# A change to a kernel

A Trainium2 kernel in Tile for eight cores. Each change is traced through the code before it is run; then its result is given, and at the end why.

## The inputs

From the reference program:

~~~python
D_MODEL = 1024
BATCH = 1
SEQ = 2048
DEPTH = 1
HEAD_DIM = 64
ATTN_WIDTH = 3 * D_MODEL // 4
N_ATTN_HEADS = ATTN_WIDTH // HEAD_DIM
CONV_WIDTH = D_MODEL - ATTN_WIDTH
MIX_WIDTH = ATTN_WIDTH + CONV_WIDTH
IN_WIDTH = 4 * ATTN_WIDTH + 4 * CONV_WIDTH
CONV_K = 3
DILATED_PATTERNS = ((128, 1), (512, 4), (2048, 16))
BLOCK = 128
ROPE_THETA = 10000.0
NORM_EPS = 1e-6
kernel_name = "hybrid_dilated_attn_shortconv_layer"
_drawn_inputs = setup_float32
def setup_float32(seed: int = 0) -> dict:
    key = jax.random.key(0)
    ks = jax.random.split(key, 6)
    x = jax.random.normal(ks[0], (BATCH, SEQ, D_MODEL), jnp.float32)
    norm_pre_g = 1.0 + 0.01 * jax.random.normal(ks[1], (D_MODEL,), jnp.float32)
    w_in = jax.random.normal(ks[2], (D_MODEL, IN_WIDTH), jnp.float32) * D_MODEL ** -0.5
    conv_w = jax.random.normal(ks[3], (CONV_K, CONV_WIDTH), jnp.float32) * CONV_K ** -0.5
    w_out = jax.random.normal(ks[4], (MIX_WIDTH, D_MODEL), jnp.float32) * MIX_WIDTH ** -0.5
    norm_post_g = 1.0 + 0.01 * jax.random.normal(ks[5], (D_MODEL,), jnp.float32)
    return {"x": x, "norm_pre_g": norm_pre_g, "w_in": w_in, "conv_w": conv_w,
            "w_out": w_out, "norm_post_g": norm_post_g}
def setup_float32(seed=0):
    import zlib
    import numpy as np
    out = dict(_drawn_inputs(seed))
    spreads = {}
    factors = {'norm_pre_g': 3.561, 'norm_post_g': 7.66}
    for name, (base, spread) in spreads.items():
        noise = np.random.default_rng([zlib.crc32(name.encode()), seed]).standard_normal(out[name].shape)
        drawn = base * np.exp(spread * noise) if base else spread * noise
        out[name] = __import__('jax').numpy.asarray(drawn.astype(out[name].dtype))
    for name, factor in factors.items():
        out[name] = (out[name] * factor).astype(out[name].dtype)
    return out
def setup_inputs():
    return {k: jnp.asarray(v).astype(jnp.bfloat16) for k, v in setup_float32(0).items()}
~~~

## The kernel

This version passes the check below.

~~~python
import numpy as np
import ml_dtypes
from concourse import mybir
import concourse.bass as bass
BF = mybir.dt.bfloat16
F32 = mybir.dt.float32
ACTF = mybir.ActivationFunctionType
ALU = mybir.AluOpType
NPBF = ml_dtypes.bfloat16
SHIFT = 24.0
LO, HI = float(NPBF(np.exp(-70.0))), float(NPBF(np.exp(70.0)))
def input_shard_spec():
    return {}
def _consts():
    pos = np.arange(2048, dtype=np.float64)
    inv = 10000.0 ** (-np.arange(32, dtype=np.float64) * 2.0 / 64)
    ang = inv[:, None] * pos[None, :]
    cos = np.tile(np.cos(ang), (4, 1))
    s = np.sin(ang)
    sin = np.concatenate([-s, s, -s, s], 0)
    cs = np.stack([cos, sin], 1).astype(NPBF)
    perm = np.zeros((128, 128))
    for p in range(128):
        perm[p ^ 32, p] = 1.0
    ident = np.eye(128)
    sq = np.stack([ident, perm], 1).astype(NPBF)
    k = np.arange(128)[:, None]
    mb = np.zeros((2, 128, 192))
    for par in range(2):
        a, i = np.divmod(np.arange(64), 32)
        q = 64 * a + 32 * par + i
        R, c = np.divmod(np.arange(64), 8)
        j4 = 16 * R + 8 * par + c
        R, c = np.divmod(np.arange(16), 2)
        j16 = 4 * R + 2 * par + c
        mb[par, :, 0:64] = k <= q[None]
        mb[par, :, 64:128] = k <= j4[None]
        for t in range(4):
            mb[par, :, 128 + 16 * t:144 + 16 * t] = k <= 32 * t + j16[None]
    mbp = np.zeros((2, 128, 128))
    for par in range(2):
        a, i = np.divmod(np.arange(64), 32)
        q = 64 * a + 32 * par + i
        R, c = np.divmod(np.arange(64), 8)
        j4 = 16 * R + 8 * par + c
        mbp[par, :, 0:64] = k >= q[None]
        mbp[par, :, 64:128] = k >= j4[None]
    qa = np.arange(128)[None]
    ma = np.broadcast_to(np.concatenate([k <= qa, k >= qa], 1)[None], (2, 128, 256))
    maskb = np.concatenate([mb, mbp, ma], 2).astype(NPBF)
    sel = np.zeros((8, 14, 128))
    for i in range(6):
        sel[i, i, 0:64] = 0.5
        if i >= 4:
            sel[i + 2, i, 64:128] = 0.5
    for i in range(4):
        for p in range(2):
            sel[2 * i + p, 6 + 2 * i + p, 64:128] = 0.5
    pair = (np.arange(128)[:, None] % 64 == np.arange(128)[None] % 64).astype(np.float32)
    hm = np.ones((8, 8), np.float32)
    hm[0, 0:2] = 0.0
    return cs, sq, maskb, sel.astype(NPBF), pair, hm
def _exact_consts():
    ang = np.arange(2048, dtype=np.float64)[:, None] * (10000.0 ** (-np.arange(32, dtype=np.float64) * 2.0 / 64))[None]
    c, s = np.cos(ang), np.sin(ang)
    rp = np.concatenate([c, c, -s, s], 1).astype(np.float32)
    qi = np.arange(128)[:, None]
    kj = np.arange(256)[None]
    ok = (qi + 128 - kj >= 0) & (qi + 128 - kj <= 128)
    mk = np.stack([ok, ok & (kj >= 128)], 0)
    return rp, np.where(mk, 0.0, -1e30).astype(np.float32), np.eye(128).astype(NPBF)
def exact_path(tc, ins, out):
    nc = tc.nc
    x = ins["x"][0]
    rp_d, mk_d, id_d = [nc.inline_tensor(a, name=f"ecst{i}") for i, a in enumerate(_exact_consts())]
    qkv = nc.dram_tensor("e_qkv", [2048, 2304], BF)
    gz = nc.dram_tensor("e_gz", [2048, 1280], F32)
    uz = nc.dram_tensor("e_uz", [2050, 256], F32)
    num = nc.dram_tensor("e_num", [3, 2048, 768], F32)
    md = nc.dram_tensor("e_md", [3, 2048, 24], F32)
    with tc.sbuf_pool(name="ec", bufs=1) as ec:
        idn = ec.tile([128, 128], BF, name="e_idn")
        nc.sync.dma_start(out=idn[:], in_=id_d[:, :])
        g8 = ec.tile([128, 1024], BF, name="e_g")
        nc.sync.dma_start(out=g8[:], in_=ins["norm_pre_g"].rearrange("(o d) -> o d", o=1).broadcast_to([128, 1024]))
        gp = ec.tile([128, 1024], BF, name="e_gp")
        nc.sync.dma_start(out=gp[:], in_=ins["norm_post_g"].rearrange("(o d) -> o d", o=1).broadcast_to([128, 1024]))
        cw = ec.tile([128, 3, 256], BF, name="e_cw")
        for j in range(3):
            nc.sync.dma_start(out=cw[:, j, :], in_=ins["conv_w"][j:j + 1, :].broadcast_to([128, 256]))
        mh = ec.tile([128, 1], F32, name="e_mh")
        nc.vector.memset(mh[:], -0.5)
        zr = ec.tile([2, 256], F32, name="e_zr")
        nc.vector.memset(zr[:], 0.0)
        nc.sync.dma_start(out=uz[0:2, :], in_=zr[:])
        def rms(wkp, xt):
            sq = wkp.tile([128, 1024], F32, name="e_sq")
            ss = wkp.tile([128, 1], F32, name="e_ss")
            nc.scalar.activation(sq[:], xt, ACTF.Square, accum_out=ss[:])
            nc.vector.tensor_scalar(ss[:], ss[:], 1.0 / 1024, 1e-6, op0=ALU.mult, op1=ALU.add)
            nc.gpsimd.tensor_tensor(ss[:], ss[:], mh[:], op=ALU.pow)
            return ss
        def silu(wkp, z, n, name):
            th = wkp.tile([128, n], F32, name=name)
            nc.scalar.activation(th[:], z, ACTF.Tanh, scale=0.5)
            nc.vector.tensor_scalar(th[:], th[:], 0.5, 0.5, op0=ALU.mult, op1=ALU.add)
            nc.vector.tensor_tensor(th[:], th[:], z, op=ALU.mult)
            return th
        with tc.sbuf_pool(name="e1", bufs=1) as e1, tc.psum_pool(name="ep1", bufs=2) as ep:
            wi = e1.tile([128, 8, 4096], BF, name="e_wi")
            nc.sync.dma_start(out=wi[:], in_=ins["w_in"].rearrange("(k p) e -> p k e", p=128))
            with tc.For_i(0, 16, 1) as i:
                r0 = i * 128
                xt = e1.tile([128, 1024], BF, name="e_x")
                nc.sync.dma_start(out=xt[:], in_=x[bass.ds(r0, 128), :])
                rp = e1.tile([128, 4, 32], F32, name="e_rp")
                nc.sync.dma_start(out=rp[:], in_=rp_d[bass.ds(r0, 128), :].rearrange("p (a f) -> p a f", a=4))
                rs = rms(e1, xt[:])
                h = e1.tile([128, 1024], BF, name="e_h")
                nc.vector.scalar_tensor_tensor(h[:], xt[:], rs[:], g8[:], op0=ALU.mult, op1=ALU.mult)
                hT = e1.tile([128, 8, 128], BF, name="e_hT")
                for k in range(8):
                    tp = ep.tile([128, 128], BF, name="e_tp")
                    nc.tensor.transpose(tp[:], h[:, 128 * k:128 * k + 128], idn[:])
                    nc.vector.tensor_copy(hT[:, k, :], tp[:])
                z = e1.tile([128, 4096], F32, name="e_z")
                for e in range(8):
                    ps = ep.tile([128, 512], F32, name="e_ps")
                    for k in range(8):
                        nc.tensor.matmul(ps[:], hT[:, k, :], wi[:, k, 512 * e:512 * e + 512], start=(k == 0), stop=(k == 7))
                    nc.scalar.activation(z[:, 512 * e:512 * e + 512], ps[:], ACTF.Copy)
                ro = e1.tile([128, 2304], BF, name="e_ro")
                zv = z[:, 0:1536].rearrange("p (h a f) -> p h a f", a=2, f=32)
                t1 = e1.tile([128, 24, 2, 32], F32, name="e_t1")
                t2 = e1.tile([128, 24, 2, 32], F32, name="e_t2")
                nc.vector.tensor_tensor(t1[:], zv, rp[:, 0:2, :].unsqueeze(1).to_broadcast([128, 24, 2, 32]), op=ALU.mult)
                for a in range(2):
                    nc.vector.tensor_tensor(t2[:, :, a, :], zv[:, :, 1 - a, :], rp[:, 2 + a, :].unsqueeze(1).to_broadcast([128, 24, 32]), op=ALU.mult)
                nc.vector.tensor_tensor(ro[:, 0:1536], t1[:].rearrange("p h a f -> p (h a f)"), t2[:].rearrange("p h a f -> p (h a f)"), op=ALU.add)
                nc.scalar.activation(ro[:, 1536:2304], z[:, 1536:2304], ACTF.Copy)
                nc.sync.dma_start(out=qkv[bass.ds(r0, 128), :], in_=ro[:])
                go = e1.tile([128, 1280], F32, name="e_go")
                nc.vector.tensor_copy(go[:, 0:768], silu(e1, z[:, 2304:3072], 768, "e_s1")[:])
                nc.vector.tensor_tensor(go[:, 768:1024], silu(e1, z[:, 3840:4096], 256, "e_s2")[:], z[:, 3328:3584], op=ALU.mult)
                nc.vector.memset(go[:, 1024:1280], 0.0)
                nc.sync.dma_start(out=gz[bass.ds(r0, 128), :], in_=go[:])
                u = e1.tile([128, 256], F32, name="e_u")
                nc.vector.tensor_tensor(u[:], z[:, 3072:3328], z[:, 3584:3840], op=ALU.mult)
                nc.sync.dma_start(out=uz[bass.ds(r0 + 2, 128), :], in_=u[:])
        for pi, d in enumerate((1, 4, 16)):
            with tc.sbuf_pool(name=f"e2_{d}", bufs=1) as e2, tc.psum_pool(name=f"ep2_{d}", bufs=2) as ep:
                nb = 16 // d
                with tc.For_i(0, 16, 1) as u:
                    res = u // nb
                    blk = u % nb
                    fst = (nb - blk) // nb
                    def rows(t, s, c0, c1):
                        return t[bass.ds(s, 128, d), c0:c1]
                    mk = e2.tile([128, 256], F32, name="e_mk")
                    nc.sync.dma_start(out=mk[:], in_=mk_d[bass.ds(fst, 1), :, :].rearrange("o p f -> p (o f)"))
                    cur = nc.s_assert_within(blk * (128 * d) + res, 0, 2047 - 127 * d, skip_runtime_bounds_check_because="blk < 16 // d and res < d")
                    prv = nc.s_assert_within((blk - 1 + fst) * (128 * d) + res, 0, 2047 - 127 * d, skip_runtime_bounds_check_because="the first block is its own predecessor")
                    qc = e2.tile([128, 2304], BF, name="e_qc")
                    nc.sync.dma_start(out=qc[:], in_=rows(qkv, cur, 0, 2304))
                    kp = e2.tile([128, 1536], BF, name="e_kp")
                    nc.sync.dma_start(out=kp[:], in_=rows(qkv, prv, 768, 2304))
                    nm = e2.tile([128, 768], F32, name="e_nm")
                    mo = e2.tile([128, 24], F32, name="e_mo")
                    for h2 in range(6):
                        tp = ep.tile([128, 3, 128], BF, name="e_tq")
                        for j, src in enumerate((qc[:, 128 * h2:128 * h2 + 128], kp[:, 128 * h2:128 * h2 + 128], qc[:, 768 + 128 * h2:896 + 128 * h2])):
                            nc.tensor.transpose(tp[:, j, :], src, idn[:])
                        qk = e2.tile([128, 3, 128], BF, name="e_qk")
                        nc.vector.tensor_copy(qk[:], tp[:])
                        for hh in range(2):
                            hd = 2 * h2 + hh
                            pr = slice(64 * hh, 64 * hh + 64)
                            sp_ = ep.tile([128, 256], F32, name="e_sp")
                            nc.tensor.matmul(sp_[:], qk[pr, 0, :], qk[pr, 1:3, :].rearrange("p a k -> p (a k)"), start=True, stop=True)
                            s = e2.tile([128, 256], F32, name="e_s")
                            nc.vector.scalar_tensor_tensor(s[:], sp_[:], 0.125, mk[:], op0=ALU.mult, op1=ALU.add)
                            nc.vector.reduce_max(mo[:, hd:hd + 1], s[:], axis=mybir.AxisListType.X)
                            ng = e2.tile([128, 1], F32, name="e_ng")
                            nc.vector.tensor_scalar(ng[:], mo[:, hd:hd + 1], -1.0, None, op0=ALU.mult)
                            p = e2.tile([128, 256], BF, name="e_p")
                            nc.scalar.activation(p[:], s[:], ACTF.Exp, bias=ng[:], accum_out=mo[:, 12 + hd:13 + hd])
                            pt = ep.tile([128, 2, 128], BF, name="e_pt")
                            for j in range(2):
                                nc.tensor.transpose(pt[:, j, :], p[:, 128 * j:128 * j + 128], idn[:])
                            pT = e2.tile([128, 2, 128], BF, name="e_pT")
                            nc.vector.tensor_copy(pT[:], pt[:])
                            op_ = ep.tile([128, 64], F32, name="e_op")
                            nc.tensor.matmul(op_[:], pT[:, 0, :], kp[:, 768 + 64 * hd:832 + 64 * hd], start=True, stop=False)
                            nc.tensor.matmul(op_[:], pT[:, 1, :], qc[:, 1536 + 64 * hd:1600 + 64 * hd], start=False, stop=True)
                            nc.vector.tensor_copy(nm[:, 64 * hd:64 * hd + 64], op_[:])
                    nc.sync.dma_start(out=rows(num[pi], cur, 0, 768), in_=nm[:])
                    nc.sync.dma_start(out=rows(md[pi], cur, 0, 24), in_=mo[:])
        with tc.sbuf_pool(name="e3", bufs=1) as e3, tc.psum_pool(name="ep3", bufs=2) as ep:
            wo = e3.tile([128, 8, 1024], BF, name="e_wo")
            nc.sync.dma_start(out=wo[:], in_=ins["w_out"].rearrange("(k p) d -> p k d", p=128))
            with tc.For_i(0, 16, 1) as i:
                r0 = i * 128
                nm = e3.tile([128, 3, 768], F32, name="e_nm3")
                mo = e3.tile([128, 3, 24], F32, name="e_mo3")
                for pi in range(3):
                    nc.sync.dma_start(out=nm[:, pi, :], in_=num[pi, bass.ds(r0, 128), :])
                    nc.sync.dma_start(out=mo[:, pi, :], in_=md[pi, bass.ds(r0, 128), :])
                go = e3.tile([128, 1280], F32, name="e_go3")
                nc.sync.dma_start(out=go[:], in_=gz[bass.ds(r0, 128), :])
                us = e3.tile([128, 3, 256], F32, name="e_us")
                for j in range(3):
                    nc.sync.dma_start(out=us[:, j, :], in_=uz[bass.ds(r0 + j, 128), :])
                xt = e3.tile([128, 1024], BF, name="e_x3")
                nc.sync.dma_start(out=xt[:], in_=x[bass.ds(r0, 128), :])
                mx = e3.tile([128, 12], F32, name="e_mx")
                nc.vector.tensor_tensor(mx[:], mo[:, 0, 0:12], mo[:, 1, 0:12], op=ALU.max)
                nc.vector.tensor_tensor(mx[:], mx[:], mo[:, 2, 0:12], op=ALU.max)
                w = e3.tile([128, 3, 12], F32, name="e_w")
                D = e3.tile([128, 12], F32, name="e_D")
                t = e3.tile([128, 12], F32, name="e_t")
                for pi in range(3):
                    nc.vector.tensor_tensor(w[:, pi, :], mo[:, pi, 0:12], mx[:], op=ALU.subtract)
                    nc.scalar.activation(w[:, pi, :], w[:, pi, :], ACTF.Exp)
                    if pi == 0:
                        nc.vector.tensor_tensor(D[:], w[:, 0, :], mo[:, 0, 12:24], op=ALU.mult)
                    else:
                        nc.vector.tensor_tensor(t[:], w[:, pi, :], mo[:, pi, 12:24], op=ALU.mult)
                        nc.vector.tensor_tensor(D[:], D[:], t[:], op=ALU.add)
                nc.vector.reciprocal(D[:], D[:])
                o = e3.tile([128, 12, 64], F32, name="e_o")
                for pi in range(3):
                    nc.vector.tensor_tensor(w[:, pi, :], w[:, pi, :], D[:], op=ALU.mult)
                    nv = nm[:, pi, :].rearrange("p (h e) -> p h e", h=12)
                    nc.vector.tensor_tensor(nv, nv, w[:, pi, :].unsqueeze(2).to_broadcast([128, 12, 64]), op=ALU.mult)
                    if pi == 1:
                        nc.vector.tensor_tensor(o[:], nm[:, 0, :].rearrange("p (h e) -> p h e", h=12), nv, op=ALU.add)
                    if pi == 2:
                        nc.vector.tensor_tensor(o[:], o[:], nv, op=ALU.add)
                mix = e3.tile([128, 1024], BF, name="e_mix")
                nc.vector.tensor_tensor(mix[:, 0:768], o[:].rearrange("p h e -> p (h e)"), go[:, 0:768], op=ALU.mult)
                for j in range(3):
                    nc.vector.tensor_tensor(us[:, j, :], us[:, j, :], cw[:, j, :], op=ALU.mult)
                    if j:
                        nc.vector.tensor_tensor(us[:, 0, :], us[:, 0, :], us[:, j, :], op=ALU.add)
                nc.vector.tensor_tensor(mix[:, 768:1024], us[:, 0, :], go[:, 768:1024], op=ALU.mult)
                mT = e3.tile([128, 8, 128], BF, name="e_mT")
                for k in range(8):
                    tp = ep.tile([128, 128], BF, name="e_tp3")
                    nc.tensor.transpose(tp[:], mix[:, 128 * k:128 * k + 128], idn[:])
                    nc.vector.tensor_copy(mT[:, k, :], tp[:])
                y = e3.tile([128, 1024], F32, name="e_y")
                for hf in range(2):
                    ps = ep.tile([128, 512], F32, name="e_ps3")
                    for k in range(8):
                        nc.tensor.matmul(ps[:], mT[:, k, :], wo[:, k, 512 * hf:512 * hf + 512], start=(k == 0), stop=(k == 7))
                    nc.scalar.activation(y[:, 512 * hf:512 * hf + 512], ps[:], ACTF.Copy)
                rs = rms(e3, y[:])
                nc.vector.scalar_tensor_tensor(y[:], y[:], rs[:], gp[:], op0=ALU.mult, op1=ALU.mult)
                ot = e3.tile([128, 1024], BF, name="e_ot")
                nc.vector.tensor_tensor(ot[:], y[:], xt[:], op=ALU.add)
                nc.sync.dma_start(out=out[bass.ds(r0, 128), :], in_=ot[:])
def kernel(tc, ins, outs):
    nc = tc.nc
    out = outs[0][0]
    with tc.sbuf_pool(name="fl", bufs=1) as fl:
        bsum = fl.tile([1, 1], F32, name="bsum")
        bint = fl.tile([1, 1], mybir.dt.int32, name="bint")
        main_path(tc, ins, out, bsum, bint)
        bad = nc.values_load(bint[:], min_val=0, max_val=1)
        with tc.If(bad != 0):
            exact_path(tc, ins, out)
def main_path(tc, ins, out, bsum, bint):
    nc = tc.nc
    x = ins["x"][0]
    w_in, w_out, conv_w = ins["w_in"], ins["w_out"], ins["conv_w"]
    cs_d, sq_d, mb_d, sel_d, pair_d, hm_d = [
        nc.inline_tensor(a, name=f"cst{i}") for i, a in enumerate(_consts())
    ]
    pid = nc.sync.partition_id()
    pidg = nc.gpsimd.partition_id()
    pidv = nc.vector.partition_id()
    parv = (pidv % 2) * 32
    with (
        tc.sbuf_pool(name="sb", bufs=1) as sb,
        tc.sbuf_pool(name="wk", bufs=2) as wk,
        tc.sbuf_pool(name="pp", bufs=4) as pp,
        tc.sbuf_pool(name="w1", bufs=1) as w1,
        tc.psum_pool(name="pm", bufs=2) as pm,
        tc.psum_pool(name="pst", bufs=4) as pst,
        tc.psum_pool(name="po", bufs=1) as po,
    ):
        xo = sb.tile([128, 2, 1024], BF, name="xo")
        for a in range(2):
            nc.sync.dma_start(
                out=xo[:, a, :],
                in_=x.rearrange("(t n) d -> t n d", t=4)[2 * a:2 * a + 2, bass.ds(pid * 64, 64), :])
        xh = sb.tile([8, 1024], BF, name="xh")
        hm = sb.tile([8, 1], F32, name="hm")
        cs = sb.tile([128, 2, 2048], BF, name="cs")
        sq = sb.tile([128, 2, 128], BF, name="sq")
        nc.scalar.dma_start(out=sq[:], in_=sq_d[:, :, :])
        ident = sq[:, 0, :]
        perm = sq[:, 1, :]
        g8 = sb.tile([14, 128], BF, name="g8")
        nc.scalar.dma_start(out=g8[0:8, :], in_=ins["norm_pre_g"].rearrange("(k p) -> k p", k=8))
        nc.scalar.dma_start(out=g8[8:14, :], in_=conv_w.rearrange("j (a p) -> (j a) p", p=128))
        wgc = sb.tile([128, 8, 1792], BF, name="wgc")
        wgc_src = w_in[:, 2304:4096].rearrange("(k p) e -> p k e", p=128)
        for a, b in ((0, 384),):
            nc.sync.dma_start(out=wgc[:, :, a:b], in_=wgc_src[:, :, a:b])
        wqkv = sb.tile([128, 3, 8, 128], BF, name="wqkv")
        offa = nc.s_assert_within(pid * 128 - ((pid + 2) // 8) * 192, 0, 704, skip_runtime_bounds_check_because="pid is in range(8)")
        offb = (pid // 2) * 128 + 64
        offag = nc.s_assert_within(pidg * 128 - ((pidg + 2) // 8) * 192, 0, 704, skip_runtime_bounds_check_because="pid is in range(8)")
        for o_ in (offa, offb):
            c_ = 0 if o_ is offa else 64
            nc.sync.dma_start(out=wqkv[:, 1, :, c_:c_ + 64],
                              in_=w_in[:, bass.ds(o_ + 768, 64)].rearrange("(k p) e -> p k e", p=128))
        nc.sync.dma_start(out=cs[:, :, 0:512], in_=cs_d[:, :, 0:512])
        nc.sync.dma_start(out=xh[0:2, :], in_=x[bass.ds((pid * 64 + 2046) % 2048, 2), :])
        nc.sync.dma_start(out=xh[2:8, :], in_=x[510:2046, :].rearrange("(t n) d -> t n d", n=512)[:, bass.ds(pid * 64, 2), :])
        nc.sync.dma_start(out=hm[:], in_=hm_d[bass.ds(pid, 1), :].rearrange("o p -> p o"))
        mh = sb.tile([128, 1], F32, name="mh")
        nc.vector.memset(mh[:], -0.5)
        nsh = sb.tile([128, 1], F32, name="nsh")
        nc.vector.memset(nsh[:], -SHIFT)
        one8 = sb.tile([8, 1], F32, name="one8")
        nc.vector.memset(one8[:], 1.0)
        V1 = sb.tile([128, 16, 192], BF, name="V1")
        V4 = sb.tile([128, 16, 192], BF, name="V4")
        V16 = sb.tile([128, 16, 192], BF, name="V16")
        nc.gpsimd.memset(V1[:, :, 64:128], 1.0)
        ho = sb.tile([128, 2, 1024], BF, name="ho")
        wu = sb.tile([128, 512], BF, name="wu")
        nc.vector.memset(wu[:], 0.0)
        for i in range(10):
            wps = pst.tile([128, 512], F32, name="s")
            nc.tensor.matmul(wps[:], wu[:, 0:128], wu[:], start=True, stop=True)
        ssq = [sb.tile([128, 1], F32, name=f"ss{a}") for a in range(2)]
        rr = [sb.tile([128, 1], F32, name=f"rr{a}") for a in range(2)]
        for a in range(2):
            nc.scalar.activation(ho[:, a, :], xo[:, a, :], ACTF.Square, accum_out=ssq[a][:])
            nc.vector.tensor_scalar(rr[a][:], ssq[a][:], 1.0 / 1024, 1e-6, op0=ALU.mult, op1=ALU.add)
            nc.gpsimd.tensor_tensor(rr[a][:], rr[a][:], mh[:], op=ALU.pow)
            nc.vector.tensor_scalar(ho[:, a, :], xo[:, a, :], rr[a][:], None, op0=ALU.mult)
        gps = pst.tile([128, 14], BF, name="s")
        nc.tensor.transpose(gps[:], g8[:], ident[0:14, 0:14])
        gT = sb.tile([128, 8], F32, name="gT")
        nc.vector.tensor_copy(gT[:], gps[:, 0:8])
        cwT = sb.tile([128, 6], F32, name="cwT")
        nc.vector.tensor_scalar(cwT[:], gps[:, 8:14], 0.5, None, op0=ALU.mult)
        hT = sb.tile([128, 8, 4, 66], BF, name="hT")
        for a in range(2):
            for k4 in range(2):
                tp = pst.tile([128, 4, 128], BF, name="s")
                for kk in range(4):
                    k = 4 * k4 + kk
                    nc.tensor.transpose(tp[:, kk, :], ho[:, a, 128 * k:128 * k + 128], ident)
                for kk in range(4):
                    k = 4 * k4 + kk
                    o_ = hT[:, k, 2 * a:2 * a + 2, 2:66]
                    i_ = tp[:, kk, :].rearrange("p (t i) -> p t i", t=2)
                    if k4 == 0:
                        nc.vector.tensor_scalar(o_, i_, gT[:, k:k + 1], None, op0=ALU.mult)
                    else:
                        nc.scalar.activation(o_, i_, ACTF.Copy, scale=gT[:, k:k + 1])
        ev = [sb.tile([128, 8, 512], BF, name=f"ev{t}") for t in range(4)]
        rc = [sb.tile([128, 8, 64], BF, name=f"rc{t}") for t in range(4)]
        dn = [sb.tile([8, 96], BF, name=f"dn{t}") for t in range(4)]
        bad8 = sb.tile([1, 8, 4], BF, name="bad8")
        badc = sb.tile([8, 4], F32, name="badc")
        with tc.collective(replica_groups=[list(range(8))],
                           shared_outs=[e[:] for e in ev + rc + dn + [bad8]], sems=14) as cc:
            mb = sb.tile([128, 576], BF, name="mb")
            sel = sb.tile([8, 14, 128], BF, name="sel")
            pair = sb.tile([128, 128], F32, name="pair")
            wo = sb.tile([128, 8, 1024], BF, name="wo")
            gp = sb.tile([128, 512], BF, name="gp")
            xr = sb.tile([128, 4, 512], BF, name="xr")
            def gather(t):
                n = cc.remote_dma_broadcast_einops(ev[t][:], hT[:, :, t, 2:66], remote_sem=cc.sems[t],
                                                   repeat="R p k f -> S p k (R f)")
                cc.wait_inc(cc.sems[t], n, acquire=[ev[t][:]])
            def load_qv(m):
                nc.gpsimd.dma_start(out=wqkv[:, m, :, 0:64],
                                    in_=w_in[:, bass.ds(offag + 768 * m, 64)].rearrange("(k p) e -> p k e", p=128))
                nc.gpsimd.dma_start(out=wqkv[:, m, :, 64:128],
                                    in_=w_in[:, bass.ds((pidg // 2) * 128 + 64 + 768 * m, 64)].rearrange("(k p) e -> p k e", p=128))
            def load_rope(eng, h):
                eng.dma_start(out=cs[:, :, 512 * h:512 * h + 512], in_=cs_d[:, :, 512 * h:512 * h + 512])
            def load_w(eng, a, b):
                eng.dma_start(out=wgc[:, :, a:b], in_=wgc_src[:, :, a:b])
            def load_wo(a):
                nc.sync.dma_start(out=wo[:, a:a + 4, :], in_=w_out.rearrange("(k p) d -> p k d", p=128)[:, a:a + 4, :])
            def load_out():
                nc.sync.dma_start(out=pair[:], in_=pair_d[:, :])
                for h in range(2):
                    nc.sync.dma_start(out=gp[64 * h:64 * h + 64, :], in_=ins["norm_post_g"][512 * h:512 * h + 512].rearrange("(o d) -> o d", o=1).broadcast_to([64, 512]))
                    nc.sync.dma_start(out=xr[64 * h:64 * h + 64, :, :],
                                      in_=x.rearrange("(t n) d -> n t d", t=4)[bass.ds(pid * 64, 64), :, 512 * h:512 * h + 512])
            ssh = sb.tile([8, 1], F32, name="ssh")
            hh = sb.tile([8, 1024], BF, name="hh")
            rh = sb.tile([8, 1], F32, name="rh")
            def halo():
                nc.scalar.activation(hh[:], xh[:], ACTF.Square, accum_out=ssh[:])
                nc.vector.tensor_scalar(rh[:], ssh[:], 1.0 / 1024, 1e-6, op0=ALU.mult, op1=ALU.add)
                nc.gpsimd.tensor_tensor(rh[:], rh[:], mh[0:8, :], op=ALU.pow)
                nc.vector.tensor_scalar(hh[:], xh[:], rh[:], hm[:], op0=ALU.mult, op1=ALU.mult)
            def halo_t():
                tph = pst.tile([128, 8, 8], BF, name="s")
                for k in range(8):
                    nc.tensor.transpose(tph[:, k, :], hh[:, 128 * k:128 * k + 128], ident[0:8, 0:8])
                nc.vector.tensor_tensor(hT[:, :, :, 0:2], tph[:].rearrange("p k (t i) -> p k t i", t=4),
                                        gT[:].unsqueeze(2).unsqueeze(3).to_broadcast([128, 8, 4, 2]), op=ALU.mult)
            sg = sb.tile([128, 6, 256], BF, name="sg")
            hTo = hT[:, :, :, 2:66]
            def silu2(dst, ps):
                th = w1.tile([128, 256], F32, name="th")
                nc.scalar.activation(th[:], ps, ACTF.Tanh, scale=0.5)
                nc.vector.scalar_tensor_tensor(dst, th[:], 1.0, ps, op0=ALU.add, op1=ALU.mult)
            def gate(i):
                ps = pst.tile([128, 512], F32, name="s")
                for k in range(8):
                    nc.tensor.matmul(ps[:, 0:256], wgc[:, k, 128 * i:128 * i + 128], hTo[:, k], start=(k == 0), stop=(k == 7))
                silu2(sg[:, i, :], ps[:, 0:256])
            cv = sb.tile([128, 2, 256], BF, name="cv")
            def conv(a):
                def proj(c, halo):
                    ps = pm.tile([128, 512], F32, name="mm")
                    n = 264 if halo else 256
                    for k in range(8):
                        nc.tensor.matmul(ps[:, 0:n], wgc[:, k, 768 + 256 * c + 128 * a:768 + 256 * c + 128 * a + 128],
                                         hT[:, k] if halo else hTo[:, k], start=(k == 0), stop=(k == 7))
                    return ps[:, 0:n]
                ch = proj(0, True)
                chs = w1.tile([128, 264], F32, name="chs")
                nc.scalar.activation(chs[:], ch, ACTF.Copy)
                yield
                c_c = proj(2, True)
                u = w1.tile([128, 4, 66], F32, name="u")
                nc.vector.tensor_tensor(u[:].rearrange("p t i -> p (t i)"), chs[:], c_c, op=ALU.mult)
                y = w1.tile([128, 4, 64], F32, name="y")
                nc.vector.tensor_scalar(y[:], u[:, :, 0:64], cwT[:, a:a + 1], None, op0=ALU.mult)
                for j in (1, 2):
                    nc.vector.scalar_tensor_tensor(y[:], u[:, :, j:j + 64], cwT[:, 2 * j + a:2 * j + a + 1], y[:], op0=ALU.mult, op1=ALU.add)
                yield
                cb = proj(1, False)
                y2 = w1.tile([128, 256], F32, name="y2")
                nc.vector.tensor_tensor(y2[:], y[:].rearrange("p t i -> p (t i)"), cb, op=ALU.mult)
                yield
                gc = proj(3, False)
                sgc = w1.tile([128, 256], F32, name="sgc")
                silu2(sgc[:], gc)
                nc.vector.tensor_tensor(cv[:, a, :], y2[:], sgc[:], op=ALU.mult)
                yield
            K = sb.tile([128, 2048], BF, name="K")
            Qs = [sb.tile([128, 512], BF, name=f"Q{t}") for t in range(4)]
            def proj_pieces(t):
                def pr(m):
                    ps = pm.tile([128, 512], F32, name="mm")
                    for k in range(8):
                        nc.tensor.matmul(ps[:], wqkv[:, m, k, :], ev[t][:, k, :], start=(k == 0), stop=(k == 7))
                    z = wk.tile([128, 512], BF, name="z")
                    nc.scalar.activation(z[:], ps[:], ACTF.Copy)
                    t1 = wk.tile([128, 512], BF, name="t1")
                    nc.vector.tensor_tensor(t1[:], z[:], cs[:, 0, 512 * t:512 * t + 512], op=ALU.mult)
                    return z, t1
                def rot(z, t1):
                    pr_ = pm.tile([128, 512], F32, name="mm")
                    nc.tensor.matmul(pr_[:], perm, z[:], start=True, stop=True)
                    t2 = wk.tile([128, 512], BF, name="t2")
                    nc.vector.tensor_tensor(t2[:], pr_[:], cs[:, 1, 512 * t:512 * t + 512], op=ALU.mult)
                    return t1, t2
                zk = pr(1)
                yield
                pv = pm.tile([128, 512], F32, name="mm")
                def vv(j):
                    for k in range(8):
                        nc.tensor.matmul(pv[:, 128 * j:128 * j + 128], ev[t][:, k, 128 * j:128 * j + 128], wqkv[:, 2, k, :],
                                         start=(k == 0), stop=(k == 7))
                vv(0)
                vv(1)
                yield
                vv(2)
                vv(3)
                v1v = V1[:, 4 * t:4 * t + 4, :].rearrange("p b (c e) -> p b c e", c=3)[:, :, 0::2, :]
                nc.vector.tensor_copy(v1v, pv[:].rearrange("p (b c e) -> p b c e", b=4, c=2))
                for j in range(4):
                    src = V1[:, 4 * t + j, :]
                    d4 = V4[32 * j:32 * j + 32, 4 * t:4 * t + 4, :]
                    d16 = V16[32 * t + 8 * j:32 * t + 8 * j + 8, :, :]
                    nc.sync.dma_start(out=d4, in_=src)
                    nc.sync.dma_start(out=d16, in_=src)
                t1, t2 = rot(*zk)
                nc.vector.tensor_tensor(K[:, 512 * t:512 * t + 512], t1[:], t2[:], op=ALU.add)
                yield
                zq = pr(0)
                yield
                t1, t2 = rot(*zq)
                Q = Qs[t]
                nc.vector.tensor_tensor(Q[0:64, :], t1[0:64, :], t2[0:64, :], op=ALU.add)
                nc.vector.tensor_tensor(
                    Q[64:128, 0:256].rearrange("p (r i) -> p r i", r=8),
                    t1[64:128, :].rearrange("p (r i) -> p r i", r=8)[:, :, bass.ds(parv, 32)],
                    t2[64:128, :].rearrange("p (r i) -> p r i", r=8)[:, :, bass.ds(parv, 32)], op=ALU.add)
                yield
            def attn_pieces(t):
                Q = Qs[t]
                oA = po.tile([128, 512], F32, name="oA")
                oB = po.tile([128, 256], F32, name="oB")
                first = [True, True]
                QA, QB, KA, KB = Q[0:64, :], Q[64:128, :], K[0:64, :], K[64:128, :]
                def scores(blocks, nA, m, aoff, moff):
                    n, nB = len(blocks), nA // 2
                    sA = pst.tile([128, 512], F32, name="s")
                    sB = pst.tile([128, 256], F32, name="s")
                    for i, (ks, vt, qa, qb) in enumerate(blocks):
                        nc.tensor.matmul(sA[0:m, nA * i:nA * i + nA], KA[:, ks], QA[:, qa], start=True, stop=True)
                        nc.tensor.matmul(sB[0:m, nB * i:nB * (i + 1)], KB[:, ks], QB[:, qb], start=True, stop=True)
                    pA = pp.tile([128, 512], BF, name="pA")
                    pB = pp.tile([128, 256], BF, name="pB")
                    nc.scalar.activation(pA[0:m, 0:nA * n], sA[0:m, 0:nA * n], ACTF.Exp, scale=0.125, bias=nsh[0:m, :])
                    a = pA[0:m, 0:n * nA].rearrange("p (b q) -> p b q", b=n)
                    nc.vector.tensor_tensor(a, a, mb[0:m, 320 + aoff:320 + aoff + nA].unsqueeze(1).to_broadcast([m, n, nA]), op=ALU.mult)
                    nc.scalar.activation(pB[0:m, 0:nB * n], sB[0:m, 0:nB * n], ACTF.Exp, scale=0.125, bias=nsh[0:m, :])
                    b = pB[0:m, 0:n * nB].rearrange("p (b q) -> p b q", b=n)
                    nc.vector.tensor_tensor(b, b, mb[0:m, moff:moff + nB].unsqueeze(1).to_broadcast([m, n, nB]), op=ALU.mult)
                    return pA, pB
                def pvs(p, blocks, nA, m):
                    pA, pB = p
                    for i, (ks, vt, qa, qb) in enumerate(blocks):
                        nc.tensor.matmul(oA[:, qa], vt[0:m, 0:128], pA[0:m, nA * i:nA * i + nA], start=first[0], stop=False, skip_group_check=True)
                        first[0] = False
                    for i, (ks, vt, qa, qb) in enumerate(blocks):
                        nc.tensor.matmul(oB[:, qb], vt[0:m, 64:192], pB[0:m, nA // 2 * i:nA // 2 * (i + 1)], start=first[1], stop=False, skip_group_check=True)
                        first[1] = False
                S_ = slice
                c0 = 4 * t
                def d1(bs, d):
                    return [(S_(128 * (b - d), 128 * (b - d) + 128), V1[:, b - d, :], S_(128 * (b - c0), 128 * (b - c0) + 128), S_(64 * (b - c0), 64 * (b - c0) + 64)) for b in bs]
                def d4(tk):
                    return [(S_(512 * tk + r, 512 * tk + 512, 4), V4[:, 4 * tk + r, :], S_(r, 512, 4), S_(r, 256, 4)) for r in range(4)]
                jobs = [(d1(range(c0, c0 + 4), 0), 128, 128, 0, 0),
                        (d1(range(max(c0, 1), c0 + 4), 1), 128, 128, 128, 192)]
                if t:
                    jobs.append((d4(t - 1), 128, 128, 128, 256))
                jobs.append((d4(t), 128, 128, 0, 64))
                jobs.append(([(S_(r, 512 * (t + 1), 16), V16[:, r, :], S_(r, 512, 16), S_(r, 256, 16)) for r in range(16)], 32, 32 * (t + 1), 32 * t, 128 + 16 * t))
                ps = {}
                for i in range(len(jobs) + 2):
                    if i < len(jobs):
                        ps[i] = scores(*jobs[i])
                        yield
                    if i >= 2:
                        pvs(ps.pop(i - 2), *jobs[i - 2][:3])
                        yield
                tA = wk.tile([128, 512], BF, name="tA")
                tB = wk.tile([128, 256], BF, name="tB")
                nc.vector.tensor_copy(tA[:], oA[:])
                nc.scalar.activation(tB[:], oB[:], ACTF.Copy)
                s_ = cc.sems[4 + t]
                n = cc.remote_dma_broadcast_einops(rc[t][0:64], tA[0:64, :], remote_sem=s_, rearrange="R p (S f) -> S p R f")
                n += cc.remote_dma_broadcast_einops(dn[t][:, 0:64], tA[64:65, :], remote_sem=s_, rearrange="R p (S f) -> S (R p) f")
                n += cc.remote_dma_broadcast_einops(rc[t][64:128, 0:4, :].rearrange("p a (b f) -> p (a b) f", b=2), tB[64:128, :], remote_sem=s_, rearrange="R p (S f) -> S p R f")
                n += cc.remote_dma_broadcast_einops(dn[t][:, 64:96], tB[0:1, :], remote_sem=s_, rearrange="R p (S f) -> S (R p) f")
                cc.wait_inc(s_, n, acquire=[rc[t][:], dn[t][:]])
                yield
            def out_pieces(t):
                cl = wk.tile([8, 96], BF, name="cl")
                nc.vector.tensor_scalar(cl[:], dn[t][:], LO, HI, op0=ALU.max, op1=ALU.min)
                rdb = wk.tile([8, 96], BF, name="rdb")
                with nc.allow_low_precision("bf16 reciprocal of a bf16 sum"):
                    nc.vector.reciprocal(rdb[:], cl[:])
                nc.vector.tensor_copy(rc[t][64:128, 4:6, :], rc[t][0:64, 6:8, :])
                m1 = wk.tile([128, 6, 64], BF, name="m1")
                nc.vector.tensor_tensor(m1[:], rc[t][:, 0:6, :], sg[:, :, 64 * t:64 * t + 64], op=ALU.mult)
                yield
                rb = pm.tile([128, 6, 64], F32, name="mm")
                for i in range(6):
                    nc.tensor.matmul(rb[:, i, :], sel[:, i, :], rdb[:, 0:64], start=True, stop=(i >= 4), skip_group_check=True)
                    if i < 4:
                        for p in range(2):
                            nc.tensor.matmul(rb[:, i, 32 * p:32 * p + 32], sel[:, 6 + 2 * i + p, :], rdb[:, 64:96], start=False, stop=(p == 1), skip_group_check=True)
                mx = wk.tile([128, 6, 64], BF, name="mx")
                nc.vector.tensor_tensor(mx[:], m1[:], rb[:], op=ALU.mult)
                yield
                yp = pm.tile([128, 512], F32, name="mm")
                for i in (6, 7, 0, 1, 2, 3, 4, 5):
                    lhs = mx[:, i, :] if i < 6 else cv[:, i - 6, 64 * t:64 * t + 64]
                    for h in range(2):
                        nc.tensor.matmul(yp[64 * h:64 * h + 64, :], lhs, wo[:, i, 512 * h:512 * h + 512], start=(i == 6), stop=(i == 5), skip_group_check=True)
                ne = wk.tile([8, 96], BF, name="ne")
                nc.vector.scalar_tensor_tensor(ne[:], cl[:], 1.0, dn[t][:], op0=ALU.mult, op1=ALU.not_equal, accum_out=badc[:, t:t + 1])
                if t == 3:
                    bp = pm.tile([1, 4], F32, name="mm")
                    nc.tensor.matmul(bp[:], one8[:], badc[:], start=True, stop=True)
                    bs = sb.tile([1, 4], BF, name="bs")
                    nc.vector.tensor_copy(bs[:], bp[:])
                    n = cc.remote_dma_broadcast_einops(bad8[:], bs[:], remote_sem=cc.sems[12], repeat="R p f -> S p R f")
                    cc.wait_inc(cc.sems[12], n, acquire=[bad8[:]])
                jk = w1.tile([128, 512], BF, name="jk")
                sy = wk.tile([128, 1], F32, name="sy")
                nc.scalar.activation(jk[:], yp[:], ACTF.Square, accum_out=sy[:])
                f0 = wk.tile([128, 512], BF, name="f0")
                nc.vector.tensor_tensor(f0[:], yp[:], gp[:], op=ALU.mult)
                yield
                p1 = pst.tile([128, 1], F32, name="s")
                nc.tensor.matmul(p1[:], pair[:], sy[:], start=True, stop=True)
                ry = wk.tile([128, 1], F32, name="ry")
                nc.vector.tensor_scalar(ry[:], p1[:], 1.0 / 1024, 1e-6, op0=ALU.mult, op1=ALU.add)
                nc.gpsimd.tensor_tensor(ry[:], ry[:], mh[:], op=ALU.pow)
                nh = 2 if t == 3 else 1
                w = 512 // nh
                for h in range(nh):
                    c_ = slice(w * h, w * h + w)
                    fo = wk.tile([128, 512], BF, name="fo")
                    nc.vector.scalar_tensor_tensor(fo[:, 0:w], f0[:, c_], ry[:], xr[:, t, c_], op0=ALU.mult, op1=ALU.add)
                    dst = ev[t][:].rearrange("p r f -> p (r f)")[:, 4096 // nh * h:4096 // nh * (h + 1)].rearrange("p (r f) -> p r f", r=8)
                    n = cc.remote_dma_broadcast_einops(dst, fo[:, 0:w], remote_sem=cc.sems[8 + t + 2 * h], repeat="R p f -> S p R f")
                    cc.wait_inc(cc.sems[8 + t + 2 * h], n, acquire=[dst])
                if t == 3:
                    nc.vector.tensor_reduce(bsum[:], bad8[:].rearrange("p r f -> p (r f)"), axis=mybir.AxisListType.X, op=ALU.add)
                    nc.vector.tensor_scalar(bint[:], bsum[:], 0.0, None, op0=ALU.is_gt)
                yield
            def store(t):
                nh = 2 if t == 3 else 1
                w = 512 // nh
                for h in range(nh):
                    for d in range(2):
                        src = ev[t][64 * d:64 * d + 64].rearrange("p r f -> p (r f)")[:, 4096 // nh * h:4096 // nh * (h + 1)].rearrange("p (r f) -> p r f", r=8)
                        o0 = 512 * d + w * h
                        nc.sync.dma_start(out=out[512 * t:512 * t + 512, o0:o0 + w].rearrange("(r i) d -> i r d", i=64), in_=src)
            with tc.manual_schedule(engines={mybir.EngineType.PE, mybir.EngineType.Pool, mybir.EngineType.SP, mybir.EngineType.DVE}):
                A = [attn_pieces(t) for t in range(4)]
                P = [proj_pieces(t) for t in range(4)]
                O = [out_pieces(t) for t in range(4)]
                C = [conv(a) for a in range(2)]
                env = {f"{n}{i}": g for n, gs in (("A", A), ("P", P), ("O", O), ("C", C)) for i, g in enumerate(gs)}
                def run(order):
                    for w in order.split():
                        if w[0] == "G":
                            gate(int(w[1]))
                        else:
                            next(env[w])
                def warm(n):
                    for i in range(n):
                        wps = pst.tile([128, 512], F32, name="s")
                        nc.tensor.matmul(wps[:], wu[:, 0:128], wu[:], start=True, stop=True)
                gather(0)
                load_qv(2)
                load_qv(0)
                load_w(nc.gpsimd, 384, 768)
                nc.gpsimd.dma_start(out=mb[:], in_=mb_d[bass.ds(pidg % 2, 1), :, :].rearrange("o p f -> p (o f)"))
                gather(1)
                load_rope(nc.gpsimd, 1)
                run("G0 G1 P0 G2 P0 P0 P0 G3 P0")
                halo()
                load_w(nc.sync, 768, 1280)
                load_w(nc.sync, 1280, 1792)
                run("A0 G4 A0 G5 A0 P1")
                gather(2)
                halo_t()
                run("A0 P1 A0 C0 P1 A0 C0 P1 A0 C0 A0 P1 A0 C0")
                load_rope(nc.sync, 2)
                nc.sync.dma_start(out=sel[:], in_=sel_d[:, :, :])
                load_wo(4)
                load_wo(0)
                run("A1")
                gather(3)
                run("P2 A1 C1 A1 P2 A1 C1 A1 P2 A1 C1 A1 P2 A1 C1 A1 P2 A1 A1")
                load_rope(nc.sync, 3)
                load_out()
                run("A2 O0 A2 P3 A2 P3 A2 O0 A2 P3 A2 O0 A2 P3 A2 O0 A2 P3 A2 A2")
                run("A3 O1 A3 A3 O1 A3 A3 O1 A3 A3 O1 A3")
                store(0)
                run("O2 A3 O2 A3 O2 A3")
                store(1)
                warm(3)
                run("O2 O3")
                warm(4)
                run("O3")
                warm(3)
                run("O3 O3")
                store(2)
                store(3)
                for k, g in env.items():
                    assert next(g, None) is None
~~~

## The check

Each version is built for the chip and then run in the instruction-level simulator with its race detector on. The run must end, and the outputs must be finite and agree with the reference within bounds. A version can fail by a data race, a semaphore race, a deadlock, NaN or inf, wrong values, a read of memory that it has not written, or a refusal by the build. The simulator fills memory that was never written with NaN and refuses most reads of bytes that still belong to an earlier tile. Tile gives a tile its slot at its first write; tiles of one tag take their slots in the order in which the code first writes them, while other ready work may be reordered; a deadlock over slots is found when the kernel is built.

## Change 1, to the kernel above

~~~diff
--- before.py
+++ after.py
@@ -550,9 +550,9 @@
                 for i in range(len(jobs) + 2):
                     if i < len(jobs):
                         ps[i] = scores(*jobs[i])
-                        yield
                     if i >= 2:
                         pvs(ps.pop(i - 2), *jobs[i - 2][:3])
+                    if i >= 1:
                         yield
                 tA = wk.tile([128, 512], BF, name="tA")
                 tB = wk.tile([128, 256], BF, name="tB")
@@ -655,29 +655,31 @@
                 load_rope(nc.gpsimd, 1)
                 run("G0 G1 P0 G2 P0 P0 P0 G3 P0")
                 halo()
+                run("G4 G5")
                 load_w(nc.sync, 768, 1280)
                 load_w(nc.sync, 1280, 1792)
-                run("A0 G4 A0 G5 A0 P1")
+                run("A0")
                 gather(2)
+                run("P1")
                 halo_t()
-                run("A0 P1 A0 C0 P1 A0 C0 P1 A0 C0 A0 P1 A0 C0")
+                run("A0 P1 A0 P1 C0 A0 P1 C0 A0 P1 C0 A0 C0")
                 load_rope(nc.sync, 2)
                 nc.sync.dma_start(out=sel[:], in_=sel_d[:, :, :])
                 load_wo(4)
                 load_wo(0)
-                run("A1")
+                load_out()
+                run("C1 A1")
                 gather(3)
-                run("P2 A1 C1 A1 P2 A1 C1 A1 P2 A1 C1 A1 P2 A1 C1 A1 P2 A1 A1")
+                run("P2 C1 A1 P2 C1 A1 P2 C1 A1 O0 P2 A1 O0 P2 A1 O0")
                 load_rope(nc.sync, 3)
-                load_out()
-                run("A2 O0 A2 P3 A2 P3 A2 O0 A2 P3 A2 O0 A2 P3 A2 O0 A2 P3 A2 A2")
-                run("A3 O1 A3 A3 O1 A3 A3 O1 A3 A3 O1 A3")
+                run("A2 P3 A1 O0 A2 P3 A2")
                 store(0)
-                run("O2 A3 O2 A3 O2 A3")
+                run("P3 A2 O1 P3 A2 O1 P3 A2 O1 A3 A2 O1 A3")
                 store(1)
-                warm(3)
-                run("O2 O3")
-                warm(4)
+                run("A3 A3 O2 A3 O2 A3 O2 A3")
+                warm(2)
+                run("O3 O2")
+                warm(5)
                 run("O3")
                 warm(3)
                 run("O3 O3")
~~~

### Trace

1. The diff, hunk by hunk.
   - Hunk 1 (`attn_pieces`): one trip of the job loop becomes one piece. The yield after `scores` goes, and a yield comes at the end of every trip with `i >= 1`. It touches tags `s`, `pA`, `pB`, `oA`, `oB`.
   - Hunk 2, first part: `G4 G5` move ahead of the two `load_w(nc.sync, ...)`. `gather(2)` moves before the first `P1`, and `halo_t()` after it. A0, P1 and C0 are re-interleaved.
   - Hunk 2, middle: `load_out()` moves before A1. C1 starts earlier, and O0 runs inside P2 and A1.
   - Hunk 2, end: A2 starts before the last A1 piece, and A3 before the last A2 piece. `store(0)` moves ahead of P3's third piece, `store(1)` also moves, `O3` precedes the last `O2`, and the `warm` counts become 2 and 5.

2. Number of pieces. For t=0 there are 4 jobs, so `range(6)`; yields at i=1..5 make 5, plus the final one, 6. For t≥1 there are 5 jobs, yields at i=1..6, plus the final one, 7. Calls:
   - A0: 1+5=6.
   - A1: 1+5+1=7.
   - A2: 3+4=7.
   - A3: 2+5=7.
   - P0 to P3: 5 each (P1 is 1+4, P3 is 2+3), matching five yields.
   - C0: 4. C1: 1+3=4.
   - O0: 3+1. O1: 4. O2: 3+1. O3: 1+1+2.

   All match, so no `next` raises StopIteration early and no code is left for the closing assert to run.

3. Does a piece with two `scores` overrun `s`? Trips i=0 and i=1 write sA, sB, sA, sB: four tiles against `bufs=4`. The next `s` tile needs one of these four released, and the only reader of each is an Exp of the same `scores` call, earlier in the code. `gate`, `halo_t`, `p1` and `warm` likewise finish with their `s` tile inside one call. No `s` tile has a reader later in code than the first write four tiles on.

4. `pA` and `pB` have four slots each. At i=2, `scores(2)` makes the third live pair, then `pvs(0)` ends the first. Middle trip i=3 again holds three at most. At A1 to A2: A1's sixth piece is i=6, which does `pvs(4)`, so no A1 pair is still to be read when A2's first piece makes two. A2 to A3 is the same. The slots suffice.

5. `oA`/`oB` have one slot each. Does A2's start before A1's last piece close a cycle? The order is `A2 P3 A1 O0 A2`. A2's first piece calls `po.tile`, but covers only i=0 and 1, with no `pvs`. The slot is taken at the first write, in A2's second piece (i=2). The seventh A1 piece, holding `nc.vector.tensor_copy(tA[:], oA[:])` and the `tB` copy, stands between. For A3: A2 has six pieces, then `A3 A2 O1 A3`; the seventh A2 piece again precedes A3's second. A0 ends before A1 begins. A shift of one call would have put a PE write ahead of the copy that frees its slot; the counts of step 2 exclude it.

6. Does `first` still hold? Job 0 is still the first `pvs` and covers all 512 columns of oA and 256 of oB; its first matmul alone has start set. The Trainium skill, on PSUM, says a start clears the bits of the whole bank for the quadrants written, so later columns overwrite and then accumulate. The `pvs` order is unchanged, and pieces interleaved between them write other tiles' banks.

7. `mm` has two slots. Only `pv` lives across a yield (P piece 2 to 3). P1: only an A0 piece lies between. P2: one C1 tile and an A1 piece; C1's tile is read within its own piece, and piece 3 reads `pv` before `rot` takes a tile. P3: an A2 piece and `store(0)`, no `mm`. O0 during P2 falls after piece 3. `rb`, `yp` and `bp` are read within their pieces. Nothing blocks.

8. `wk` and `w1`. `z` and `t1` of `zk` live over P pieces 1 to 3, and the next `z` is made in piece 4. `chs`, `y`, `y2` belong to one conv at a time, since C0 ends before C1. With O3's first piece before O2's last, `cl`, `rdb`, `m1` take their second slot, while O2's fourth piece reads only `f0` and `sy`, which O3 does not write until its third piece. Each fits.

9. Are all inputs written before their moved readers?
   - G4 and G5 read `wgc` columns 512 to 767, filled by `load_w(nc.gpsimd, 384, 768)` before G0.
   - C0 reads columns from 768 and the halo columns of hT: both loads and `halo_t()` precede it, and `halo()` precedes that.
   - P1 reads ev[1] and cs 512 to 1023, after `gather(1)` and `load_rope(nc.gpsimd, 1)`.
   - P2 follows `gather(2)` and rope 2; P3 follows `gather(3)` and rope 3.
   - O0's first piece needs rc[0], dn[0] (A0 finished) and sg (G0 to G5 done). Its second needs `sel`, its third `wo`, `gp` and cv; C1's fourth piece stands just before O0's first. Its fourth needs `pair` and `xr`, now loaded earlier.
   - A2's first piece follows P2's fifth; A3's first follows P3's fifth.
   - O3's third piece reads badc columns 0 to 2, written by the third pieces of O0, O1, O2, all earlier.

10. Cross-core reuse of ev. O0's fourth piece overwrites ev[0] on every core. Can a slow core still read ev[0] in P0? Its rc[0] send needs tA, which needs A0's scores and sums, hence the K, V and Q matmuls over ev[0]. The sender's `fo` depends on `f0`, `mx`, `m1`, and so on `cc.wait_inc(s_, n, acquire=[rc[t][:], dn[t][:]])` counting all cores. The same chain covers t=1 to 3. It is a chain of data and semaphores, not of issue order.

11. Does `store(0)` ahead of P3's V4/V16 copies block the SP queue for ever? It waits for every core's O0 fourth piece. That piece depends on rc[0], loads and O0 work, all earlier in every core's code, none on P3's copies. `store(1)` follows O1's fourth call, and stores 2 and 3 follow all of O2 and O3. The waits point backwards.

12. `gather(2)` before `halo_t()`: the gather reads hT columns 2 to 65, `halo_t` writes columns 0 and 1; they are disjoint. P2's V16 writes start at partition 64, while A1's last job reads `vt[0:64]`. Semaphore indices (0-3, 4-7, 8-11, 13, 12) keep one use each.

13. Weighing: the change is an order change whose counts close exactly. The riskiest new access is the A2 and A3 sums in the single `oA`/`oB` slots, closed by `if i >= 1:` keeping the first `pvs` in the second piece, after the predecessor's copies. The order of ACT's work is not fixed by the printed lines, but its dependencies also point backwards. The forecast is a pass.

Verdict before the run: it passes the check (chance of passing: 90 in 100).

### Result

The version passed the check.

## Why change 1 passed

A near version read memory that it had not written, or went out of bounds:

~~~text
concourse.bass_interp.WorkerFailure: Worker process crashed during simulation: 1 (exit code 1), 4 (exit code 1), 5 (exit code 1), 7 (exit code 1), 8 (exit code 1)
Worker 1 raised RuntimeError: Attempt to read data for sbuf tensor gp_255 (id: 49) accessed memory that's uninitialized
(The other workers' errors are in this exception's `raised`, and on stderr.)
~~~

From that version to this one:

~~~diff
--- before.py
+++ after.py
@@ -668,9 +668,9 @@
                 load_wo(4)
                 load_wo(0)
+                load_out()
                 run("C1 A1")
                 gather(3)
                 run("P2 C1 A1 P2 C1 A1 P2 C1 A1 O0 P2 A1 O0 P2 A1 O0")
                 load_rope(nc.sync, 3)
-                load_out()
                 run("A2 P3 A1 O0 A2 P3 A2")
                 store(0)
~~~

The nearest break is the tile `gp`. `load_out()` writes `gp`, `pair` and `xr`. O0's third piece reads `gp` in `nc.vector.tensor_tensor(f0[:], yp[:], gp[:], op=ALU.mult)`. This change pulls three O0 pieces into `run("P2 C1 A1 ... O0 P2 A1 O0 P2 A1 O0")`, so that read is now reached there. In this version `load_out()` stands before `run("C1 A1")`, so the DMAs into `gp` come first in the code and the read waits for them.

The near version left `load_out()` after `load_rope(nc.sync, 3)`, behind that run. Its message says `gp_255` was read while uninitialized; the read is O0's `f0` line, the only line that reads `gp`, and O0's third piece alone runs it ahead of `load_out()` there. O0's fourth piece, which reads `pair` and `xr`, already stood behind `load_out()` there.

The kernel before the change also had the late `load_out()`. It was protected because every O0 piece came after it, beginning with `run("A2 O0 ...")`.

The deciding rule comes from the code and the message: Tile orders a read behind the writes already traced, so a writer placed later in the code orders nothing for that read. The simulator's refusal shows the fault; on a chip the multiply would take stale bytes (not run).

The trace in hindsight. The forecast was right. Step 9 decided it: it lists `gp` among the needs of O0's third piece, with step 1 recording that `load_out()` moves before A1. It does not name that move as the line that closes `gp`, and step 13 puts the main risk on `oA`/`oB`, where the piece counts do close.

One slip, in step 9: "C1's fourth piece stands just before O0's first". The order is `C1 A1 O0`, with an A1 piece between; the conclusion stands. The piece counts of step 2, the slots of steps 3 to 8 and the semaphore indices of step 12 recount correctly. The pass settles, for the simulator, the doubts of steps 5, 10 and 11.

To carry over. When generator pieces are pulled earlier in a hand-written Tile schedule, list every tile each piece reads and check that the load writing it still stands earlier in the code. Here that meant moving `load_out()` ahead of O0's third piece.
